# A change to a kernel

A Trainium2 kernel in raw Bass. Each change is traced through the code before it is run; then its result is given, and at the end why.

## The inputs

From the reference program:

~~~python
D_MODEL = 1024
BATCH = 1
SEQ = 512
DEPTH = 2
HEAD_DIM = 64
FOX_HEADS = 6
DIFF_HEADS = 4
DIFF_QK_DIM = 32
DIFF_V_DIM = 64
DSA_HEADS = 6
DSA_KV_DIM = 64
IDX_HEADS = 4
IDX_DIM = 64
DSA_TOPK = 256
ROPE_THETA = 500000.0
ROPE_FRACTION = 4
Q_BLOCK = 128
NORM_EPS = 1e-6
FFN_HIDDEN = -(-8 * D_MODEL // (3 * 256)) * 256
MIX_WIDTH = FOX_HEADS * HEAD_DIM + DIFF_HEADS * DIFF_V_DIM + DSA_HEADS * HEAD_DIM
SPLIT_SIZES = (
    FOX_HEADS * HEAD_DIM,
    FOX_HEADS * HEAD_DIM,
    FOX_HEADS * HEAD_DIM,
    FOX_HEADS,
    DIFF_HEADS * 2 * DIFF_QK_DIM,
    DIFF_HEADS * 2 * DIFF_QK_DIM,
    DIFF_HEADS * DIFF_V_DIM,
    DSA_HEADS * HEAD_DIM,
    DSA_KV_DIM,
    DSA_KV_DIM,
    IDX_HEADS * IDX_DIM,
    IDX_DIM,
    IDX_HEADS,
)
IN_WIDTH = sum(SPLIT_SIZES)
GRID_W = 64
CTX_LEN = 256
ROPE_THETA_2 = 10000.0
A_HEADS = 8
A_KV_HEADS = 2
A_WINDOW = 128
A_BLOCK = 128
B_HEADS = 8
B_Q_LORA = 384
B_KV_LORA = 256
B_NOPE = 64
B_ROPE = 32
B_V = 64
B_BLOCK = 128
def setup_inputs(seed=0):
    out = dict(first_inputs(seed))
    for name, value in second_inputs(seed + 1).items():
        if name != "x":
            out[name + "_2"] = value
    return out
def setup_inputs(seed=0):
    import zlib
    import numpy as np
    out = dict(_drawn_inputs(seed))
    spreads = {}
    factors = {'attn_norm': 4.018,
     'fox_qn': 8.0,
     'fox_kn': 8.0,
     'diff_qn': 8.0,
     'diff_kn': 8.0,
     'diff_lk1': 4.837,
     'diff_lq2': 2.741,
     'diff_subln': 8.0,
     'dsa_qn': 8.0,
     'dsa_kn': 8.0,
     'ffn_norm': 4.813,
     'ctx_2': 3.185,
     'ada_b_2': 8.0,
     'norm_g_2': 8.0,
     'a_sink_2': 8.0,
     'b_q_norm_g_2': 8.0,
     'b_w_uq_2': 5.306,
     'b_kv_norm_g_2': 8.0,
     'c_rpb_2': 8.0}
    for name, (base, spread) in spreads.items():
        noise = np.random.default_rng([zlib.crc32(name.encode()), seed]).standard_normal(out[name].shape)
        drawn = base * np.exp(spread * noise) if base else spread * noise
        out[name] = __import__('jax').numpy.asarray(drawn.astype(out[name].dtype))
    for name, factor in factors.items():
        out[name] = (out[name] * factor).astype(out[name].dtype)
    return out
~~~

## The kernel

This version passes the check below. Parts that the changes do not touch are left out, as marked.

~~~python
from contextlib import ExitStack
import numpy as np
import concourse.bass as bass
from concourse import mybir
F32 = mybir.dt.float32
F32R = mybir.dt.float32r
ALU = mybir.AluOpType
ACT = mybir.ActivationFunctionType
AX = mybir.AxisListType
ds = bass.ds
P = 128
DM = 1024
KD = DM // P
S = 512
# ... lines 15 to 22 left out
NA = NT + NC
# ... lines 24 to 59 left out
def shape_tables():
# ... lines 61 to 71 left out
    col = np.arange(64)
# ... lines 73 to 96 left out
class Base(dict):
    def add(self, counts, times=1):
# ... lines 99 to 105 left out
class Chain:
    def __init__(self, sem):
        self.sem, self.n = sem, 1
    def step(self, ins):
        self.n = self.n + 1
        return ins.then_inc(self.sem, 1)
    def wait(self, e):
        if self.n != 1:
            e.wait_ge(self.sem, self.n)
def build_program(nc, I, consts, out):
    ctx = ExitStack()
    with ctx:
# ... lines 118 to 130 left out
        sink = fixed("sink", [P, 8])
# ... lines 132 to 151 left out
        R = X0 + KD * S * 4
# ... lines 153 to 232 left out
        bias2 = [at(f"bias2_{i}", [P, 2, 16, 64], F32, (R, R2 + 16384)[i]) for i in range(2)]
# ... lines 234 to 263 left out
        TAIL = B1 + 68352
        z_unit = at("z_unit", [P, S], F32, TAIL)
        inv_stage2 = at("inv_stage2", [P, NT, P], F32, TAIL + 2048)
        neg_max2, sums2, sums_inv2, sink_part, max2 = (at(n, [P, 96], F32, TAIL + 4096 + 384 * i) for i, n in enumerate(
            ("neg_max2", "sums2", "sums_inv2", "sink_part", "max2")))
        seed2 = sink_part
        vecs = at("vecs", [127, P], F32, R + 19000 - 19000 % 32)
        pad_rows = at("pad_rows", [CH, 16, 128], F32, PJ_END + 24576)
        ps = ctx.enter_context(nc.psum_tensor("ps", [P, 8, 512], F32))
        flat = ps[:].rearrange("p b c -> p (b c)")
# ... lines 274 to 283 left out
        sig = Signals()
        sig.x_loaded = semaphore("x_loaded")
        sig.x_half0 = semaphore("x_half0")
        sig.x_half1 = semaphore("x_half1")
        sig.consts = semaphore("consts")
        sig.pad_done = semaphore("pad_done")
        sig.pad_store = semaphore("pad_store")
        sig.out_stored = semaphore("out_stored")
        sig.out_scaled = semaphore("out_scaled")
        sig.w_high_done = semaphore("w_high_done")
        sig.w_low_done = semaphore("w_low_done")
        sig.w_used = semaphore("w_used")
        sig.bank_done = semaphore("bank_done")
        sig.evac_act = semaphore("evac_act")
        sig.evac_vec = semaphore("evac_vec")
        sig.sq_ready = semaphore("sq_ready")
        sig.sq_added = semaphore("sq_added")
        sig.ctx_copied = semaphore("ctx_copied")
        sig.gate_scaled = semaphore("gate_scaled")
        sig.silu_scaled = semaphore("silu_scaled")
        sig.sum_step = semaphore("sum_step")
        sig.root_ready = semaphore("root_ready")
        sig.inv_ready = semaphore("inv_ready")
        sig.full_ready = semaphore("full_ready")
        sig.part_high = semaphore("part_high")
        sig.part_low = semaphore("part_low")
        sig.ctx_part = semaphore("ctx_part")
        sig.staged_ready = semaphore("staged_ready")
        sig.qk_bank = semaphore("qk_bank")
        sig.qk_ready = semaphore("qk_ready")
        sig.scores_ready = semaphore("scores_ready")
        sig.max_ready = semaphore("max_ready")
        sig.probs_ready = semaphore("probs_ready")
        sig.probs_turned = semaphore("probs_turned")
        sig.turned_ready = semaphore("turned_ready")
        sig.turned_second = semaphore("turned_second")
        sig.sum_inverse = semaphore("sum_inverse")
        sig.o_ready = semaphore("o_ready")
        sig.o_done = semaphore("o_done")
        sig.eps_ready = semaphore("eps_ready")
        sig.parts_squared = semaphore("parts_squared")
        sig.parts_summed = semaphore("parts_summed")
        sig.parts_rooted = semaphore("parts_rooted")
        sig.parts_ready = semaphore("parts_ready")
        sig.gate_signed = semaphore("gate_signed")
        sig.gate_logs = semaphore("gate_logs")
        sig.gate_ready = semaphore("gate_ready")
        sig.gates_summed = semaphore("gates_summed")
        sig.gate_copied = semaphore("gate_copied")
        sig.gate_low = semaphore("gate_low")
        sig.idx_rotated = semaphore("idx_rotated")
        sig.z_store0 = semaphore("z_store0")
        sig.z_store1 = semaphore("z_store1")
        sig.z_load0 = semaphore("z_load0")
        sig.silu_ready = semaphore("silu_ready")
        sig.prod_ready = semaphore("prod_ready")
        sig.bias_load0 = semaphore("bias_load0")
        sig.bias_load1 = semaphore("bias_load1")
        sig.bias_masked = semaphore("bias_masked")
        sig.pool_prep = semaphore("pool_prep")
        sig.mod_ready = semaphore("mod_ready")
        sig.side_landed = semaphore("side_landed")
        sig.ada_landed0 = semaphore("ada_landed0")
        sig.ada_landed1 = semaphore("ada_landed1")
        sig.ada_half = semaphore("ada_half")
        sig.ada_added = semaphore("ada_added")
        sig.ada_done = semaphore("ada_done")
        sig.ada_taken = semaphore("ada_taken")
        sig.cond_ready = semaphore("cond_ready")
        sig.x_turned = semaphore("x_turned")
        sig.w_gated = semaphore("w_gated")
        sig.gate_stored = semaphore("gate_stored")
        sig.gate_landed = semaphore("gate_landed")
        sig.x_copied = semaphore("x_copied")
        sig.idx_staged = semaphore("idx_staged")
        sig.idx_turned = semaphore("idx_turned")
        sig.idx_copied = semaphore("idx_copied")
        sig.idx_scores = semaphore("idx_scores")
        sig.idx_relu = semaphore("idx_relu")
        sig.idx_used = semaphore("idx_used")
        sig.combined = semaphore("combined")
        sig.inverse_wide = semaphore("inverse_wide")
        sig.qk_high = semaphore("qk_high")
        sig.wide_ready = semaphore("wide_ready")
        sig.o_scaled = semaphore("o_scaled")
        sig.fold_ready = semaphore("fold_ready")
        sig.fold_taken = semaphore("fold_taken")
        sig.pair_squared = semaphore("pair_squared")
        sig.pair_summed = semaphore("pair_summed")
        sig.pair_rooted = semaphore("pair_rooted")
        sig.pair_inverse = semaphore("pair_inverse")
        sig.pair_wide = semaphore("pair_wide")
        sig.pair_done = semaphore("pair_done")
        sig.keep_ready = semaphore("keep_ready")
        sig.half_scored = semaphore("half_scored")
        sig.sink_ready = semaphore("sink_ready")
        sig.sink_exp = semaphore("sink_exp")
        sig.rope_staged = semaphore("rope_staged")
        sig.keys_staged = semaphore("keys_staged")
        sig.pair_staged = semaphore("pair_staged")
# ... lines 384 to 386 left out
            ctx.enter_context(nc.semaphore(n)) for n in ("vec_steps", "act_steps", "pool_steps", "pe_steps", "sp_steps"))
        stands_alone = ctx.enter_context(nc.semaphore("stands_alone"))
        def alone(e):
            e.sem_inc(stands_alone, 1)
# ... lines 391 to 441 left out
        class Product(Stage):
# ... lines 443 to 473 left out
            def spots(self, i, nk):
                tiles = list(self.order())
# ... lines 476 to 557 left out
        class Modulation:
# ... lines 559 to 566 left out
            def multiply(self, e, B, g, half, ch):
# ... lines 568 to 570 left out
                for k in range(4 * half, 4 * half + 4):
                    ch.wait(e)
                    for v in range(2):
                        acc, w, c = ada_acc[:, 2 * (g % 2) + v, :], ada_w[:, k, :], cond[:, k, v:v + 1]
                        if k == 0:
                            ins = e.tensor_scalar(acc, w, c, None, ALU.mult)
                        else:
                            ins = e.scalar_tensor_tensor(out=acc, in0=w, scalar=c, in1=acc, op0=ALU.mult, op1=ALU.add)
# ... lines 579 to 584 left out
            def total(self, e, B, g):
                e.wait_ge(sig.ada_added, B["ada_added"] + g + 1)
                e.wait_ge(sig.ada_taken, B["ada_taken"] + g)
                for m in range(self.SHARE):
                    for v in range(2):
                        mm = e.matmul(ps[:, 7, 2 * m + v:2 * m + v + 1], ada_acc[:, 2 * (g % 2) + v, m * P:(m + 1) * P], ones[:, 0:1],
                                      start=True, stop=True)
                mm.then_inc(sig.ada_done, 1)
# ... lines 593 to 608 left out
        class InProduct(Product):
# ... lines 610 to 696 left out
            scored = [(3, 0, 1), (3, 0, 2), (3, 1, 1), (4, 0, 0), (4, 0, 2), (4, 1, 0)]
# ... lines 698 to 772 left out
            def prepare(self, e, B, L, ch):
# ... lines 774 to 782 left out
                ch.wait(e)
# ... lines 784 to 786 left out
            def gate_signs(self, e, B, ch):
                zf, az, lg, mn = self.gate_fields()
                self.evacuated(e, B, 1)
                ch.wait(e)
                ch.step(e.tensor_tensor(zf, proj[:, :, FF:FF + FH], bc(self.row("fox_fb").unsqueeze(1), [P, NT, FH]), ALU.add))
                ch.wait(e)
                ch.step(e.tensor_scalar(mn, zf, 0.0, None, ALU.min))
                e.scalar_tensor_tensor(out=az, in0=zf, scalar=-1.0, in1=zf, op0=ALU.mult, op1=ALU.max).then_inc(sig.gate_signed, 1)
            def gate_sums(self, e, B, L, ch):
# ... lines 796 to 798 left out
                ch.wait(e)
# ... lines 800 to 802 left out
                ch.wait(e)
# ... lines 804 to 816 left out
            def stage_index(self, e, B, ch):
                for c, heads in ((IQ, IH), (IK, 1)):
                    ins = self.turn(e, ch, proj[:, :, c:c + heads * 64].rearrange("p t (h w) -> p t h w", h=heads), heads, 64)
                    if c == IQ:
                        ins.then_inc(sig.idx_rotated, 1)
# ... lines 822 to 824 left out
                ch.wait(e)
                e.tensor_copy(idx_keys[:].rearrange("p t (c w) -> p t c w", c=2),
                              bc(proj[:, :, IK:IK + 64].unsqueeze(2), [P, NT, 2, 64])).then_inc(sig.idx_staged, 1)
            def sum_squares(self, e, B, p):
# ... lines 829 to 831 left out
                e.reduce_sum(x.table(0), s4, AX.X).then_inc(sig.parts_summed, 1)
            def scale(self, e, B, ch, p):
# ... lines 834 to 836 left out
                ch.wait(e)
                v = x.view()
                ch.step(e.tensor_tensor(v, v, bc(x.table(280).unsqueeze(3), [P, NT, x.heads, x.width]), ALU.mult))
                ch.wait(e)
                for n, (name, c, heads) in enumerate(x.gains):
                    y = x.view(c, heads)
                    ins = e.tensor_tensor(y, y, bc(self.row(name).unsqueeze(1).unsqueeze(1), [P, NT, heads, x.width]), ALU.mult)
                    if x.turn or n < len(x.gains) - 1:
                        ch.step(ins)
                if x.turn:
                    ins = self.turn(e, ch, v, x.heads, x.width)
                ins.then_inc(sig.parts_ready, 1)
            def weigh_index(self, e, B, ch, n):
                t, c = self.rounds[n]
                w, sc = (t + 1) * P, score_tile(t)
                for half in range(2):
                    m, h = 2 * n + half, 2 * c + half
                    e.wait_ge(sig.idx_relu, B["idx_relu"] + m + 1)
                    if m == 0:
                        ch.wait(e)
                    else:
                        e.wait_ge(sig.idx_used, B["idx_used"] + m)
                    add = cst("causal")[:, 512 - w:512] if h == 0 else sc
                    e.scalar_tensor_tensor(out=sc, in0=relu_s[:, m % 4, 0:w], scalar=proj[:, t, IW + h:IW + h + 1],
                                           in1=add, op0=ALU.mult, op1=ALU.add).then_inc(sig.idx_used, 1)
# ... lines 862 to 953 left out
        class AddOut(Evac):
# ... lines 955 to 960 left out
            def vector(self, e, B, L, st, i, ch):
                follow, last = Base(B), self.follow and i == st.groups - 1
                follow.add(st.counts)
                for n, m, t0, nt in st.order():
# ... lines 965 to 967 left out
                    if self.gate is None:
                        e.tensor_tensor(x, ps[:, bank, 0:nt], x, ALU.add).then_inc(sig.evac_vec, 1)
                    else:
                        g = mod[:, self.gate, 16 + k, (0 if t0 == 0 else 1):(1 if t0 == 0 else 2)]
                        e.scalar_tensor_tensor(out=x, in0=ps[:, bank, 0:nt], scalar=g, in1=x, op0=ALU.mult, op1=ALU.add).then_inc(sig.evac_vec, 1)
# ... lines 973 to 997 left out
        class LatentOut(Evac):
            GROUP = (0, 0, 0, 1, 1)
# ... lines 1000 to 1012 left out
            def scalar(self, e, B, L, st, i, ch):
                e.wait_ge(sig.combined, B["combined"])
                for n, m, t0, nt in st.order():
# ... lines 1016 to 1019 left out
                    ins = e.activation(self.squared(c)[:, t0:t0 + nt], src, ACT.Square)
                    if t0:
                        ins.then_inc(sig.sq_ready, 1)
                    e.activation(lat_hi[:, c, t0:t0 + nt], src, ACT.Copy, scale=self.gain(c)).then_inc(sig.part_high, 1)
            def vector(self, e, B, L, st, i, ch):
                ch.wait(e)
# ... lines 1026 to 1030 left out
            def gpsimd(self, e, B, L, st, i, ch):
                n = 0
                for m in range(st.tiles):
                    c = self.k0 + m
                    if self.added(c):
# ... lines 1036 to 1039 left out
                        total = lat_sum[:, self.GROUP[c], :]
                        e.tensor_tensor(total, total, self.squared(c), ALU.add).then_inc(sig.sq_added, 1)
# ... lines 1042 to 1055 left out
        class QueriesUp(Product):
# ... lines 1057 to 1070 left out
            def scalar(self, e, B, L, ch):
                for b, i, odd in self.each(B):
                    self.cuts(e, b, i, odd, cut_high)
                    if i == 0:
                        bank = self.bank(0, 6)
                        e.wait_ge(sig.sum_step, B["sum_step"] + 1)
                        for g, size in enumerate((QL, KVL)):
                            ins = e.activation(lat_inv[:, g, :], ps[:, bank, g * NA:g * NA + NA], ACT.Sqrt, scale=1.0 / size, bias=eps_col[:, 0:1])
                        ins.then_inc(sig.root_ready, 1)
# ... lines 1080 to 1089 left out
        class KeysIn(Product):
# ... lines 1091 to 1093 left out
            def sync(self, e, B, L, ch):
                w = I["ab_in_w_2"][0]
                for j in range(2):
                    e.wait_ge(sig.w_low_done, B["piece"] + j + 1)
                    dst = w_raw[j][:, 0:4 * 288].rearrange("p (k c) -> p k c", k=4)
                    e.dma_start(dst[:, :, 256:288], by_k(w, 4 * j, 4, slice(KR, KR + 32))).then_inc(sig.side_landed, 16)
                    e.wait_ge(sig.side_landed, B["side_landed"] + 16 * (j + 1))
                    e.dma_start(dst[:, :, 0:256], by_k(w, 4 * j, 4, slice(KA, KA + 256))).then_inc(landed[j], 16)
# ... lines 1102 to 1265 left out
        class Gained(Stage):
# ... lines 1267 to 1295 left out
            def gpsimd(self, e, B, L, ch):
                for k in range(1, KD):
# ... lines 1298 to 1300 left out
                    e.tensor_tensor(square_sum[:], square_sum[:], self.squares_[:, k % 2, :], ALU.add).then_inc(sig.sq_added, 1)
# ... lines 1302 to 1312 left out
            def root(self, e, B, dst, src):
                e.wait_ge(sig.sum_step, B["sum_step"] + 1)
                e.activation(dst, src, ACT.Sqrt, scale=1.0 / DM, bias=eps_col[:, 0:1]).then_inc(sig.root_ready, 1)
# ... lines 1316 to 1357 left out
        class WideUnit:
            def __init__(self, kind, group, head, chunk, t0, tiles, q, k, value, q_low=None, k_low=None):
                self.q_low, self.k_low = q_low, k_low
                self.kind, self.group, self.head, self.chunk, self.t0, self.tiles = kind, group, head, chunk, t0, tiles
                self.q, self.k, self.value = q, k, value
                self.cols = len(tiles) * P
        class WidePairs(Stage):
            ORDER = (("H0", 0), ("T1", 0), ("T1", 1), ("H0", 1), ("T1", 2), ("H1", 0), ("H0", 2), ("H1", 1), ("T0", 0), ("H1", 2), ("T0", 1), ("T0", 2))
            def __init__(self, units, turns, first_turn, prologue, o_all, vector_banks, grid=False, lows=()):
                self.units, self.turns, self.first_turn, self.prologue = units, turns, first_turn, prologue
                self.o_all, self.vector_banks, self.grid, self.lows = o_all, vector_banks, grid, lows
                self.probs, self.probs_t = (probs3, probs_t3) if grid else (probs2, probs_t2)
                self.steps = []
                for u, x in enumerate(units):
                    if x.tiles[0][2]:
                        self.steps += [(u, (j,)) for j in range(len(x.tiles))]
                    else:
                        self.steps.append((u, tuple(range(len(x.tiles)))))
                self.col = [0]
                for _, js in self.steps:
                    self.col.append(self.col[-1] + 2 * len(js))
                self.first, self.final = {}, {}
                for s, (u, _) in enumerate(self.steps):
                    self.first.setdefault(u, s)
                    self.final[u] = s
                self.ends = {s: u for u, s in self.final.items()}
                N, U = len(self.steps), len(units)
                self.N, self.U = N, U
                self.mid = {}
                for i, (it, *_) in enumerate(turns):
                    if i >= prologue:
                        self.mid.setdefault(it, []).append(i)
                self.paired = [self.local(s) and units[self.steps[s][0]].kind != "mla" for s in range(N)]
                self.rest = [self.total(s) > 512 * self.banks_of(s) for s in range(N)]
                self.sinks = sum(x.kind == "window" for x in units)
                self.spare, prior = {}, None
                for s in range(-1, N):
                    for event in [("turn", i) for i in self.mid.get(s, [])] + ([("wide", self.ends[s])] if s in self.ends else []):
                        self.spare[event] = prior
# ... lines 1397 to 1410 stand in the diff
                return self.units[self.steps[s][0]]
            def tile(self, s):
                u, js = self.steps[s]
                return self.units[u].tiles[js[0]]
            def local(self, s):
                return self.tile(s)[2] * P
            def keys(self, s):
                return self.local(s) + CTX
            def total(self, s):
                return (self.col[s + 1] - self.col[s]) * self.keys(s)
            def banks_of(self, s):
                return self.vector_banks[self.unit(s).kind]
            def base(self, s):
                return 1536 * (s % 2)
            def start(self, s):
                return self.base(s) + (512 - self.local(s) if self.local(s) else 0)
            def row(self, s, r):
                n = self.keys(s)
                return flat[:, self.start(s) + r * n:self.start(s) + (r + 1) * n]
# ... lines 1430 to 1433 left out
            def firsts(self, s):
                return min(512 * self.banks_of(s), self.total(s))
            def seconds(self, s):
                return sum(self.rest[:s])
# ... lines 1438 to 1441 left out
            def tensor(self, e, B, L, ch):
                def turn(i, bank):
# ... lines 1444 to 1448 left out
                    mm.then_inc(sig.qk_bank, 1)
                def scores(s):
                    u, js = self.steps[s]
                    x = self.units[u]
                    block, lo, nl, mask = self.tile(s)
                    n, w = self.keys(s), nl * P
                    if js[0] == 0:
                        e.wait_ge(sig.qk_ready, B["qk_ready"] + self.first_turn[x.group])
                    if s == 1:
                        e.wait_ge(sig.qk_ready, B["qk_ready"] + self.prologue)
# ... lines 1459 to 1477 left out
                    else:
                        for where, n in self.ORDER:
                            m = int(where[1])
                            if where == "T0" and n == 0:
                                e.wait_ge(sig.half_scored, B["half_scored"] + sum(map(bool, self.paired[:s + 1])))
# ... lines 1483 to 1486 left out
                            if where == "T1" and n == 2:
                                mm.then_inc(sig.half_scored, 1)
# ... lines 1489 to 1491 left out
                    mm.then_inc(sig.scores_ready, 1)
# ... lines 1493 to 1503 left out
                def values(s):
                    u, js = self.steps[s]
# ... lines 1506 to 1510 left out
                    for c, j in enumerate(js):
                        for i in range(nb):
                            for m in range(2):
                                b = (m * len(js) + c) * nb + i
# ... lines 1515 to 1517 left out
                def wide(u):
                    self.spare_bank(e, B, ("wide", u))
                    e.wait_ge(sig.staged_ready, B["staged_ready"] + u + 1)
                    for t in range(len(self.units[u].tiles)):
# ... lines 1522 to 1525 left out
                if not self.grid:
                    keep_warm(e, 6, 4)
                for s in range(-1, self.N + 1):
                    if s == 1:
                        keep_warm(e, 6, 3)
                    if s + 1 < self.N:
                        scores(s + 1)
                    if s == 0:
                        keep_warm(e, 6, 10 if self.grid else 5)
                    if 0 <= s < self.N:
# ... lines 1536 to 1544 left out
                    if s in self.ends:
                        wide(self.ends[s])
            def scalar(self, e, B, L, ch):
                def copy_turned(i, bank):
                    _, g, dst, _, rows_, n, _, kind = self.turns[i]
                    e.wait_ge(sig.qk_bank, B["qk_bank"] + i + 1)
                    if i >= self.prologue and g >= 2:
                        last = max(s for s in range(self.N) if self.unit(s).group == g - 2)
                        e.wait_ge(sig.scores_ready, B["scores_ready"] + last + 1)
                    src = ps[0:rows_, bank, 0:n * P]
                    if kind == "two":
                        src = src.rearrange("p (m b c) -> p m b c", m=2, c=P)
                    else:
                        src = src.rearrange("p (b c) -> p b c", c=P)
# ... lines 1559 to 1571 stand in the diff
                                               bias=neg_max2[:, c:c + 1], accum_out=sums2[:, c:c + 1])
                            if t < tiles - 1:
                                ch.step(ins)
                        ins.then_inc(sig.probs_ready, 1)
                def copy_probs(s):
                    a, b = 512 * self.banks_of(s), self.total(s)
                    e.wait_ge(sig.probs_turned, B["probs_turned"] + 2 * s + 2)
                    if s >= 2:
                        e.wait_ge(sig.o_ready, B["o_ready"] + s - 1)
                    e.activation(self.probs_t[s % 2][:, a:b], flat[:, self.base(s) + a:self.base(s) + b], ACT.Copy).then_inc(sig.turned_second, 1)
                def copy_o(u):
                    x = self.units[u]
                    e.wait_ge(sig.o_ready, B["o_ready"] + self.final[u] + 1)
                    if u:
                        e.wait_ge(sig.o_scaled, B["o_scaled"] + u)
                    e.activation(o_raw2[:, 0:x.cols], ps[:, 6, 0:x.cols], ACT.Copy).then_inc(sig.o_done, 1)
                def sink_exp(u):
                    a, b = self.col[self.first[u]], self.col[self.final[u] + 1]
# ... lines 1590 to 1599 left out
                def load_bias(p):
                    for m in range(2):
                        for half in range(2):
                            e.dma_start(bias2[p % 2][64 * half:64 * half + 64, m, 1:15, :],
# ... lines 1604 to 1609 left out
                if self.grid:
                    load_bias(1)
                for s in range(-1, self.N + 1):
                    if 0 <= s < self.N and self.rest[s]:
                        copy_probs(s)
                    for i in self.mid.get(s, [])[:1]:
                        copy_turned(i, 7)
                    if s + 1 < self.N:
                        exps(s + 1)
                    for i in self.mid.get(s, [])[1:]:
                        copy_turned(i, 7)
                    if s in self.cut_at:
                        p, c = self.cut_at[s]
                        if p >= 2:
                            e.wait_ge(sig.scores_ready, B["scores_ready"] + 4 * (p - 2) + 4)
                        pair_high(e, p, c)
                    if s - 1 in self.ends:
                        copy_o(self.ends[s - 1])
                    if s + 1 in self.ends and self.grid and self.ends[s + 1] + 2 < self.U:
                        load_bias(self.ends[s + 1] + 2)
                    if s - 1 in self.ends and self.ends[s - 1] + 1 < self.U:
                        load_z(self.ends[s - 1] + 1)
                    if s + 1 in self.ends and self.units[self.ends[s + 1]].kind == "window":
                        sink_exp(self.ends[s + 1])
# ... lines 1634 to 1676 stand in the diff
                def invert(u):
                    a, b = self.col[self.first[u]], self.col[self.final[u] + 1]
                    e.wait_ge(sig.probs_ready, B["probs_ready"] + 2 * self.final[u] + 2)
                    if self.units[u].kind == "window":
                        e.wait_ge(sig.sink_exp, B["sink_exp"] + u + 1)
                        ch.step(e.tensor_tensor(sums2[:, a:b], sums2[:, a:b], sink_part[:, a:b], ALU.add))
                        ch.wait(e)
                    ch.step(e.reciprocal(sums_inv2[:, a:b], sums2[:, a:b]))
                    if u:
                        e.wait_ge(sig.inverse_wide, B["inverse_wide"] + u)
                    ch.wait(e)
                    dst = inv_stage2[:, 0:len(self.units[u].tiles), :].rearrange("p t (m d) -> p (t m) d", m=2)
                    e.tensor_copy(dst, bc(sums_inv2[:, a:b].unsqueeze(2), [P, b - a, 64])).then_inc(sig.staged_ready, 1)
                def copy_probs(s):
                    n = self.firsts(s)
                    e.wait_ge(sig.probs_turned, B["probs_turned"] + 2 * s + 1)
                    if s >= 2:
                        e.wait_ge(sig.o_ready, B["o_ready"] + s - 1)
                    e.tensor_copy(self.probs_t[s % 2][:, 0:n], flat[:, self.base(s):self.base(s) + n]).then_inc(sig.turned_ready, 1)
                def low_turned(i, bank):
# ... lines 1697 to 1699 left out
                    if kind == "two":
                        src = src.rearrange("p (m b c) -> p m b c", m=2, c=P)
                        ch.step(e.tensor_tensor(lows[0], src[:, 0], high[:, 0].bitcast(F32), ALU.subtract))
                        e.tensor_tensor(lows[1], src[:, 1], high[:, 1].bitcast(F32), ALU.subtract).then_inc(sig.qk_ready, 1)
                    else:
                        e.tensor_tensor(lows, src.rearrange("p (b c) -> p b c", c=P), high.bitcast(F32), ALU.subtract).then_inc(sig.qk_ready, 1)
# ... lines 1706 to 1708 left out
                def gate_wide(u):
# ... lines 1710 to 1715 left out
                    if self.grid:
                        z = backwards(z)
                        w, i = (y.rearrange("p (r c) -> p r c", c=64) for y in (w, i))
                    e.tensor_tensor(w, i, z, ALU.mult).then_inc(sig.wide_ready, 1)
                if not self.grid:
                    for kv in range(2):
                        key = qkv_a[:, :, 512 + 64 * kv:576 + 64 * kv]
                        e.tensor_copy(key_stage[kv][:].rearrange("p t (c w) -> p t c w", c=2),
                                      bc(key.unsqueeze(2), [P, NA, 2, 64])).then_inc(sig.keys_staged, 1)
                for i in range(self.prologue):
                    low_turned(i, i)
                for s in range(-1, self.N + 1):
                    if self.grid and s == self.N:
                        gate_piece(e, {n: B[n] for n in ("gate_landed", "pair")}, 1, gate_row, 3)
                    if s - 1 in self.ends:
                        gate_wide(self.ends[s - 1])
# ... lines 1732 to 1742 stand in the diff
                        p, c = self.cut_at[s]
                        pair_low(e, B, p, c, 2 * (p - 1) + c + 1)
                    if not self.grid and self.N - 6 <= s < self.N - 2:
                        low_part(s - self.N + 6)
            def gpsimd(self, e, B, L, ch):
                if not self.grid:
                    e.tensor_copy(kvx[:, :, :, 128:160], bc(k_rope.unsqueeze(2), [P, NA, BH, 32])).then_inc(sig.rope_staged, 1)
                else:
                    e.wait_ge(sig.bias_load1, B["bias_load1"] + 64)
                    mask_bias(e, 1)
                for u, x in enumerate(self.units):
                    e.wait_ge(sig.wide_ready, B["wide_ready"] + u + 1)
                    e.wait_ge(sig.o_done, B["o_done"] + u + 1)
                    e.tensor_tensor(self.o_all[:, x.chunk, x.t0:x.t0 + x.cols], o_raw2[:, 0:x.cols], wide2[:, 0:x.cols], ALU.mult).then_inc(sig.o_scaled, 1)
                    p = u + 2
                    if self.grid and p < self.U:
# ... lines 1759 to 1769 left out
        def pair_low(e, B, p, c, n):
            src, high, low = pair_parts(p, c)
            e.wait_ge(sig.qk_high, B["qk_high"] + n)
            e.tensor_tensor(low, src, high.bitcast(F32), ALU.subtract).then_inc(sig.qk_ready, 1)
        class PairAhead(Stage):
            counts = {"qk_high": 2, "qk_ready": 2}
# ... lines 1776 to 1786 left out
        def mask_bias(e, p):
            b = bias2[p % 2][:, :, 1:15, :]
            cm = con[:, CONST_AT["colmask"][0]:CONST_AT["colmask"][1]].unsqueeze(1).unsqueeze(1).to_broadcast([P, 2, 14, 64])
            e.tensor_tensor(b, b, cm, ALU.add).then_inc(sig.bias_masked, 1)
        class BiasAhead(Stage):
            counts = {"bias_load0": 64, "bias_masked": 1}
            aside = True
            def scalar(self, e, B, L, ch):
                for m in range(2):
                    for half in range(2):
                        e.dma_start(bias2[0][64 * half:64 * half + 64, m, 1:15, :], bias_source(m, half)).then_inc(sig.bias_load0, 16)
            def gpsimd(self, e, B, L, ch):
                e.wait_ge(sig.bias_load0, B["bias_load0"] + 64)
# ... lines 1800 to 1807 left out
        class Start(Stage):
# ... lines 1809 to 1814 left out
            def sync(self, e, B, L, ch):
# ... lines 1816 to 1825 left out
                e.dma_start(sink[:], bass.AP(I["a_sink_2"].tensor, 0, [[0, P], [1, 8]])).then_inc(sig.consts, 16)
# ... lines 1827 to 1868 left out
                ch.step(e.tensor_copy(band_r[:, 0:P], cst("before")))
                ch.step(e.tensor_copy(band_r[:, P:3 * P], cst("causal")[:, 256:512]))
            def scalar(self, e, B, L, ch):
                e.dma_start(con[:, 0:P], consts[:, 0:P]).then_inc(sig.x_loaded, 16)
                for name, w in VEC_ROWS:
                    src = I[name]
                    flat = src.rearrange("a b -> (a b)") if len(src.shape) == 2 else src
                    e.dma_start(vecs[VEC_AT[name]:VEC_AT[name] + w, :], flat.rearrange("(k p) -> k p", p=P)).then_inc(sig.x_loaded, 16)
# ... lines 1877 to 1882 left out
        def bc(a, shape):
            return a.to_broadcast(shape)
        def rotate(e, ch, x1, x2, c, s, tmps):
            a, b, c2, d = tmps
            ch.wait(e)
# ... lines 1888 to 1891 left out
            ch.wait(e)
# ... lines 1893 to 1897 left out
        def top_round(e, ch, t):
            ch.wait(e)
            alone(e)
            ch.step(e.max(top8[:], score_tile(t)))
            ch.wait(e)
# ... lines 1903 to 1911 left out
        class CausalPairs(Stage):
# ... lines 1913 to 1915 left out
            def __init__(self):
                self.units, self.turns, self.first_turn = [], [], []
                col = lambda c: (lambda t: proj[:, t, c:c + P])
# ... lines 1919 to 1931 left out
                N, U = len(self.steps), len(self.units)
# ... lines 1933 to 1957 left out
            def final(self, u):
# ... lines 1959 to 1968 left out
            def tensor(self, e, B, L, ch):
                def turn(i):
# ... lines 1971 to 1976 left out
                    mm.then_inc(sig.qk_bank, 1)
                def scores(s):
                    u, t = self.steps[s]
                    x, n = self.units[u], (t + 1) * P
                    if t == 0:
                        e.wait_ge(sig.qk_ready, B["qk_ready"] + self.first_turn[x.group][1])
# ... lines 1983 to 1998 left out
                    mm.then_inc(sig.scores_ready, 1)
# ... lines 2000 to 2059 left out
            def scalar(self, e, B, L, ch):
                def copy_turned(i):
                    _, dst, _, g = self.turns[i]
                    e.wait_ge(sig.qk_bank, B["qk_bank"] + i + 1)
                    if g >= 2:
                        e.wait_ge(sig.scores_ready, B["scores_ready"] + self.first_turn[g - 1][0])
                    e.activation(dst[:], ps[:, 7, :], ACT.Copy).then_inc(sig.qk_ready, 1)
                def exps(s):
                    u, t = self.steps[s]
                    n = (t + 1) * P
                    e.wait_ge(sig.max_ready, B["max_ready"] + s + 1)
                    if s >= 3:
                        e.wait_ge(sig.probs_turned, B["probs_turned"] + s - 2)
                    for m in range(2):
                        c = 2 * s + m
                        ins = e.activation(probs1[s % 3][:, m, 0:n], ps[:, self.bank(s, m), 0:n], ACT.Exp,
                                           bias=neg_max[:, c:c + 1], accum_out=sums[:, c:c + 1])
                        if m == 0:
                            ch.step(ins)
                    ins.then_inc(sig.probs_ready, 1)
                def copy_probs(s):
                    u, t = self.steps[s]
                    n = (t + 1) * P
                    e.wait_ge(sig.probs_turned, B["probs_turned"] + s + 1)
                    if s >= 2:
                        e.wait_ge(sig.o_ready, B["o_ready"] + s - 1)
                    e.activation(probs_t1[s % 2][:, :, 0:n], self.both(s, n), ACT.Copy).then_inc(sig.turned_second, 1)
# ... lines 2087 to 2093 left out
                def copy_o(u):
                    e.wait_ge(sig.o_ready, B["o_ready"] + self.final(u) + 1)
# ... lines 2096 to 2107 left out
                def root():
                    e.wait_ge(sig.pair_summed, B["pair_summed"] + 1)
                    e.activation(pair_root[:], ps[:, 7, 0:16], ACT.Sqrt, scale=1.0 / 64, bias=eps_col[:, 0:1]).then_inc(sig.pair_rooted, 1)
# ... lines 2111 to 2129 left out
            def vector(self, e, B, L, ch):
                def maxima(s):
                    u, t = self.steps[s]
                    e.wait_ge(sig.scores_ready, B["scores_ready"] + s + 1)
                    e.tensor_reduce(out=neg_max[:, 2 * s:2 * s + 2], in_=self.both(s, (t + 1) * P), op=ALU.max, axis=AX.X,
                                    negate=True).then_inc(sig.max_ready, 1)
                def invert(u):
                    s0, s1 = 2 * NT * u, 2 * NT * (u + 1)
                    e.wait_ge(sig.probs_ready, B["probs_ready"] + self.final(u) + 1)
                    ins = e.reciprocal(sums_inv[:, s0:s1], sums[:, s0:s1])
                    if self.units[u].kind == "diff":
                        ch.step(ins)
                        ch.wait(e)
                        second = sums_inv[:, s0:s1].rearrange("p (t m) -> p t m", m=2)[:, :, 1]
                        ins = e.tensor_scalar(second, second, lam[:, 5:6], None, ALU.mult)
                    ins.then_inc(sig.sum_inverse, 1)
                def keep(t):
                    ch.wait(e)
# ... lines 2148 to 2177 left out
            def gpsimd(self, e, B, L, ch):
# ... lines 2179 to 2181 left out
                e.tensor_copy(keys_twice[:].rearrange("p t (c w) -> p t c w", c=2),
                              bc(key.unsqueeze(2), [P, NT, 2, 64])).then_inc(sig.keys_staged, 1)
                def add_halves(u):
# ... lines 2185 to 2188 left out
                    e.tensor_tensor(o_diff[half, n // 2, :], wide1[u % 2][half, :], fold_part[half, :], ALU.add).then_inc(sig.fold_taken, 1)
# ... lines 2190 to 2212 left out
        class ContextIn(Stage):
# ... lines 2214 to 2219 left out
            def rows(self, e, B, ch):
# ... lines 2221 to 2223 left out
                ch.wait(e)
# ... lines 2225 to 2245 left out
        class ModNorm(Stage):
# ... lines 2247 to 2261 left out
            def cut_chunk(self, e, B, k):
                for src, nt, t0, v in self.summed if k else ():
# ... lines 2264 to 2266 left out
                    total = mod_sum[:, t0:t0 + nt]
                    e.tensor_tensor(total, total, self.squared(k, t0, nt), ALU.add).then_inc(sig.sq_added, 1)
            def cut_piece(self, e, B):
                pass
            def scalar(self, e, B, L, ch):
# ... lines 2272 to 2286 left out
                e.activation(mod_inv[:, 0:n], ps[:, self.sum_bank, 0:n], ACT.Sqrt, scale=1.0 / DM, bias=eps_col[:, 0:1]).then_inc(sig.root_ready, 1)
                for k in range(KD):
                    e.wait_ge(sig.full_ready, B["full_ready"] + k + 1)
                    for src, nt, t0, v in self.halves:
                        ins = e.activation(h2_hi[:, k, t0:t0 + nt], mod_full[:, k % 2, t0:t0 + nt], ACT.Identity, bias=self.shift(k, v))
                    ins.then_inc(sig.part_high, 1)
# ... lines 2293 to 2311 left out
            def vector(self, e, B, L, ch):
# ... lines 2313 to 2315 left out
                for a, b in ((0, NT), (NT, NA)):
                    e.tensor_copy(mod_stage[:, a:b, :], bc(mod_inv[:, a:b].unsqueeze(2), [P, b - a, P])).then_inc(sig.staged_ready, 1)
                def full(k):
# ... lines 2319 to 2322 left out
                    for src, nt, t0, v in self.halves:
                        if k == 0:
                            e.wait_ge(sig.inverse_wide, B["inverse_wide"] + v + 1)
                        ins = e.scalar_tensor_tensor(out=mod_full[:, k % 2, t0:t0 + nt], in0=src[:, k, :], scalar=self.gain(k, v),
                                                     in1=ps[:, self.wide_banks[v], 0:nt], op0=ALU.mult, op1=ALU.mult)
                    ins.then_inc(sig.full_ready, 1)
                def low(k):
                    e.wait_ge(sig.part_high, B["part_high"] + k + 1)
                    for src, nt, t0, v in self.halves:
                        ins = e.scalar_tensor_tensor(out=h2_lo[:, k, t0:t0 + nt], in0=mod_full[:, k % 2, t0:t0 + nt], scalar=self.shift(k, v),
                                                     in1=h2_hi[:, k, t0:t0 + nt].bitcast(F32), op0=ALU.add, op1=ALU.subtract)
                    ins.then_inc(sig.part_low, 1)
# ... lines 2335 to 2356 left out
        class Rotary2(Stage):
# ... lines 2358 to 2361 left out
            def vector(self, e, B, L, ch):
                for n, (x, h, pr, f) in enumerate(self.parts):
                    cs, sn = (bc(cst(g + f).rearrange("p (t d) -> p t d", t=NT).unsqueeze(2), [P, NT, h, pr]) for g in ("cos", "sin"))
                    tmps = [self.tmp[:, i, :, 0:h * pr].rearrange("p t (h d) -> p t h d", h=h) for i in range(4)]
                    ins = rotate(e, ch, x[:, :, :, :, 0], x[:, :, :, :, 1], cs, sn, tmps)
# ... lines 2367 to 2382 left out
        class RowsProduct(WideProduct):
# ... lines 2384 to 2405 left out
            def scalar(self, e, B, L, ch):
# ... lines 2407 to 2416 left out
                for t in range(NT):
# ... lines 2418 to 2420 left out
                    e.activation(out_inv[:, t:t + 1], out_sum[:, 2 * t + 1:2 * t + 2], ACT.Sqrt, scale=1.0 / DM,
                                 bias=out_base[:, t:t + 1]).then_inc(sig.root_ready, 1)
# ... lines 2423 to 2565 left out
        grid = WidePairs(*grid_units(), o_all3, {"grid": 1}, grid=True)
# ... lines 2567 to 2618 left out
        def enter(e, B, before, but=()):
            for n in sorted({n for s in before for n, v in s.counts.items() if v and n not in STREAM + but}):
                e.wait_ge(sems[n], B[n])
        def run(e, engine, ch, barrier=True):
# ... lines 2623 to 2707 left out
~~~

## The check

Each version is built for the chip and then run in the instruction-level simulator with its race detector on. The run must end, and the outputs must be finite and agree with the reference within bounds. A version can fail by a data race, a semaphore race, a deadlock, NaN or inf, wrong values, a read of memory that it has not written, or a refusal by the build. The simulator fills memory that was never written with NaN and refuses most reads of bytes that still belong to an earlier tile.

## Change 1, to the kernel above

~~~diff
--- before.py
+++ after.py
@@ -1397,14 +1397,14 @@
                         prior = ("qk_ready" if event[0] == "turn" else "wide_ready", event[1] + 1)
                 self.cut_at = {4 * p - 4 + c: (p, c) for p in range(1, U) for c in range(2)} if grid else {}
                 T = len(turns)
-                self.counts = {"qk_bank": T, "qk_ready": T + len(self.cut_at), "scores_ready": N, "half_scored": sum(map(bool, self.paired)), "max_ready": N,
+                self.counts = {"qk_bank": T, "qk_ready": T + len(self.cut_at), "scores_ready": N, "half_scored": sum(map(bool, self.paired)), "max_ready": 2 * N,
                                "probs_ready": 2 * N, "probs_turned": 2 * N, "turned_ready": N, "turned_second": sum(self.rest), "o_ready": N,
                                "o_done": U, "inverse_wide": U, "wide_ready": U, "o_scaled": U, "staged_ready": U,
                                "qk_high": T + len(self.cut_at), "z_load0": 16 * U, "sink_ready": self.sinks, "sink_exp": self.sinks}
                 if not grid:
                     self.counts.update({"part_high": 4, "part_low": 4})
                 if grid:
-                    self.counts.update({"bias_load0": 64 * (U // 2 - 1), "bias_load1": 64 * (U // 2), "bias_masked": U - 1, "max_ready": 2 * N})
+                    self.counts.update({"bias_load0": 64 * (U // 2 - 1), "bias_load1": 64 * (U // 2), "bias_masked": U - 1})
                 else:
                     self.counts.update({"keys_staged": 2, "rope_staged": 1})
             def unit(self, s):
@@ -1559,13 +1559,10 @@
                     e.activation(dst, src, ACT.Copy).then_inc(sig.qk_high, 1)
                 def exps(s):
                     n, tiles = self.keys(s), len(self.steps[s][1])
-                    if not self.grid:
-                        e.wait_ge(sig.max_ready, B["max_ready"] + s + 1)
                     if s >= 2:
                         e.wait_ge(sig.probs_turned, B["probs_turned"] + 2 * s - 2)
                     for m in range(2):
-                        if self.grid:
-                            e.wait_ge(sig.max_ready, B["max_ready"] + 2 * s + m + 1)
+                        e.wait_ge(sig.max_ready, B["max_ready"] + 2 * s + m + 1)
                         for t in range(tiles):
                             r, c = m * tiles + t, self.col[s] + 2 * t + m
                             ins = e.activation(self.probs[s % 2][:, r * n:(r + 1) * n], self.row(s, r), ACT.Exp,
@@ -1634,43 +1631,38 @@
                     if not self.grid and self.N - 6 <= s < self.N - 2:
                         high_part(s - self.N + 6)
             def vector(self, e, B, L, ch):
-                def maxima(s):
+                def maxima(s, m):
                     x, (u, js) = self.unit(s), self.steps[s]
-                    n, tiles, two = self.keys(s), len(js), slice(self.col[s], self.col[s + 1])
-                    e.wait_ge(sig.scores_ready, B["scores_ready"] + s + 1)
+                    n, tiles, c = self.keys(s), len(js), slice(self.col[s] + m, self.col[s + 1], 2)
+                    if m == 0:
+                        e.wait_ge(sig.scores_ready, B["scores_ready"] + s + 1)
                     if not self.grid:
-                        scored, top, own = flat[:, self.start(s):self.start(s) + self.total(s)], neg_max2[:, two], sink[:, x.head:x.head + 2]
-                        if tiles == 1:
-                            scored, by_head = scored.rearrange("p (m n) -> p m n", m=2), top
-                        else:
-                            scored = scored.rearrange("p (m t n) -> p m t n", m=2, t=tiles)
-                            by_head, top = top.rearrange("p (t m) -> p m t", m=2), top.rearrange("p (t m) -> p t m", m=2)
-                            own = bc(own.unsqueeze(1), [P, tiles, 2])
-                        ins = e.tensor_reduce(out=by_head, in_=scored, op=ALU.max, axis=AX.X, negate=True)
+                        at = self.start(s) + m * tiles * n
+                        ins = e.tensor_reduce(out=neg_max2[:, c], in_=flat[:, at:at + tiles * n].rearrange("p (t n) -> p t n", t=tiles),
+                                              op=ALU.max, axis=AX.X, negate=True)
                         if x.kind == "window":
                             ch.step(ins)
                             ch.wait(e)
-                            ins = e.scalar_tensor_tensor(out=top, in0=own, scalar=-1.0, in1=top, op0=ALU.mult, op1=ALU.min)
+                            ins = e.scalar_tensor_tensor(out=neg_max2[:, c], in0=bc(sink[:, x.head + m:x.head + m + 1], [P, tiles]), scalar=-1.0,
+                                                         in1=neg_max2[:, c], op0=ALU.mult, op1=ALU.min)
                         ins.then_inc(sig.max_ready, 1)
                         return
-                    b = self.base(s)
-                    ch.step(e.tensor_reduce(out=seed2[:, two], in_=flat[:, b + 512:b + 1024].rearrange("p (m n) -> p m n", m=2),
-                                            op=ALU.max, axis=AX.X))
-                    j = js[0]
-                    if j == 0:
-                        e.wait_ge(sig.bias_masked, B["bias_masked"] + u)
+                    b, j, two = self.base(s), js[0], slice(self.col[s], self.col[s + 1])
+                    if m == 0:
+                        ch.step(e.tensor_reduce(out=seed2[:, two], in_=flat[:, b + 512:b + 1024].rearrange("p (m n) -> p m n", m=2),
+                                                op=ALU.max, axis=AX.X))
+                        if j == 0:
+                            e.wait_ge(sig.bias_masked, B["bias_masked"] + u)
+                        ch.wait(e)
+                    a = flat[:, b + 1024 * m:b + 1024 * m + 512]
+                    bias = bias2[u % 2][:, m, 7 - 2 * j:15 - 2 * j, :].rearrange("p r c -> p (r c)")
+                    alone(e)
+                    ch.step(e.tensor_tensor_reduce(a, a, bias, 1.0, seed2[:, c], ALU.add, ALU.max, max2[:, c]))
                     ch.wait(e)
-                    for m in range(2):
-                        a = flat[:, b + 1024 * m:b + 1024 * m + 512]
-                        bias = bias2[u % 2][:, m, 7 - 2 * j:15 - 2 * j, :].rearrange("p r c -> p (r c)")
-                        c = slice(2 * s + m, 2 * s + m + 1)
-                        alone(e)
-                        ch.step(e.tensor_tensor_reduce(a, a, bias, 1.0, seed2[:, c], ALU.add, ALU.max, max2[:, c]))
-                        ch.wait(e)
-                        e.tensor_scalar(neg_max2[:, c], max2[:, c], -1.0, None, ALU.mult).then_inc(sig.max_ready, 1)
+                    e.tensor_scalar(neg_max2[:, c], max2[:, c], -1.0, None, ALU.mult).then_inc(sig.max_ready, 1)
                 def sink_in(u):
                     x, a, b = self.units[u], self.col[self.first[u]], self.col[self.final[u] + 1]
-                    e.wait_ge(sig.max_ready, B["max_ready"] + self.final[u] + 1)
+                    e.wait_ge(sig.max_ready, B["max_ready"] + 2 * self.final[u] + 2)
                     view = lambda t: t[:, a:b].rearrange("p (t m) -> p t m", m=2)
                     e.tensor_tensor(view(sink_part), view(neg_max2), bc(sink[:, x.head:x.head + 2].unsqueeze(1), [P, len(x.tiles), 2]),
                                     ALU.add).then_inc(sig.sink_ready, 1)
@@ -1732,11 +1724,13 @@
                     if s in self.ends:
                         invert(self.ends[s])
                     if s + 1 < self.N:
-                        maxima(s + 1)
+                        maxima(s + 1, 0)
+                    if 0 <= s < self.N:
+                        copy_probs(s)
+                    if s + 1 < self.N:
+                        maxima(s + 1, 1)
                     if s + 1 in self.ends and self.units[self.ends[s + 1]].kind == "window":
                         sink_in(self.ends[s + 1])
-                    if 0 <= s < self.N:
-                        copy_probs(s)
                     for i in self.mid.get(s, []):
                         low_turned(i, 7)
                     if s in self.cut_at:
~~~

### Trace

1. The hunks in order.
 - `counts["max_ready"]` becomes `2 * N` for both kinds of WidePairs, and the grid override goes.
 - `exps(s)` always waits `2 * s + m + 1` inside the m loop.
 - `maxima(s, m)` handles one head. It touches `neg_max2`, `seed2`, `max2`, `sink`, `bias2` and the PSUM banks of `base(s)`.
 - `sink_in` waits `2 * self.final[u] + 2`.
 - In the vector loop `copy_probs(s)` moves between `maxima(s + 1, 0)` and `maxima(s + 1, 1)`; `sink_in` follows the second.

2. Is the count of `max_ready` right? Outside the grid each call ends with one `ins.then_inc(sig.max_ready, 1)`, so step 0 gives 1 and 2, step 5 gives 11 and 12, and step N-1 gives 2N-1 and 2N. The grid gives one per call from the final `tensor_scalar`. `exps` waits 1, 2 at s=0, 11, 12 at s=5, and 2N at the end. `counts` agrees. All increments come from the Vector queue, which the Trainium skill (PSUM, "Engine vs sequencer instructions") describes as strict FIFO, so head 0's value cannot be met by head 1's increment.

3. Do the columns match? `slice(col[s] + m, col[s + 1], 2)` with two tiles and col[s]=10 gives 10, 12 for m=0 and 11, 13 for m=1. `exps` uses `col[s] + 2 * t + m`, the same four. With one tile there is one column. In the grid col[s]=2s, so the slice yields 2s+m alone, as `c` did before.

4. Do the PSUM ranges match? `at = start + m * tiles * n`, length `tiles * n`, viewed as (t n). `exps` reads `row(s, m * tiles + t)` at `start + r * n`. These are equal. The output [P, tiles] fits the reduction over n. The sink broadcast is [P,1] to [P,tiles], with in1 and out the same shape. Operands are one PSUM input for the reduce and SBUF for the combine; both are legal on Vector.

5. Is the same-engine read after write covered? The window case has `ch.step(ins)`, `ch.wait(e)` before the combine in each half. In the grid, `seed2[:, two]` is stepped and waited at m=0 before either head's reduce; m=1 reads a seed already waited on. `max2` is stepped and waited before the negation in each half. `bias_masked` is waited at m=0 when j is 0, ahead of both halves. Covered.

6. Does `sink_in` see both halves? It waits for `2 * final + 2`, the total after the last head, and stands after `maxima(s + 1, 1)`. At final=3 it waits 8. Yes.

7. Can the moved `copy_probs(s)` block for ever? It waits `probs_turned` 2s+1, which needs the probabilities of step s, which need `max_ready` 2s+2, given in the preceding iteration. At s=0 that is max_ready 2, issued at s=-1. For s >= 2 it waits `o_ready` s-1, from values(s-2). Scores of s+1 were already required for `maxima(s + 1, 0)`. `exps(s + 1)` m=1 waits 2s+4, given after this copy; the copy itself does not need it. No cycle among the printed lines. Whether a left-out Tensor line waits on `max_ready` cannot be read.

8. What does releasing head 0 early allow? After max_ready 2s+1 the Scalar engine may run head 0's Exp while Vector still has `maxima(s, 1)` ahead. The question is which banks the two touch.
 Grid: local is 512, so start=base and n=768. Head 0's Exp reads base..base+767, bank 0 and half of bank 1. Vector's head 1 works on `b + 1024`..`b + 1535`, bank 2. The bank 1 seeds for both heads were read before the first release. No shared bank.

9. Non-grid unit without local keys: n=256 and start=base. With two tiles head 0 has base..base+511 and head 1 base+512..base+1023. Separate banks.

10. Non-grid unit with local keys: it has one tile per step (`(u, (j,))`). `start = base + 512 - local`, `n = local + 256`. Row 0 ends at base+512-local+local+256 = base+768 for any local. With local=256: row 0 is base+256..base+767, banks 0 and 1; row 1 is base+768..base+1279, banks 1 and 2. With local=384: row 0 starts at 128 and ends at 767, row 1 runs 768..1407. The boundary always falls in the middle of bank 1, on all 128 partitions.
 So head 0's Exp reads bank 1 columns 0..255 while head 1's reduce reads bank 1 from column 256. Before the change one reduce covered both heads ahead of the single `max_ready`, so Exp always came after it.

11. Does anything order those two? Exp(s, 0) waits `2 * s + 1` and an older `probs_turned`. `maxima(s, 1)` waits nothing from Scalar for this step; its `scores_ready` wait is under m == 0. `copy_probs(s - 1)` between them waits on PE's turning of step s-1, not on Exp(s, 0). At s=0 there is no copy at all (`0 <= s` fails at s=-1), so reduce(0, 1) is issued straight behind head 0's work, just as Exp(0, 0) is released. Nothing closes it.

12. Is read against read harmful? The Trainium skill (PSUM, "PSUM bank collisions") says every pairing of two different engines on one bank and quadrant collides, Scalar read with Vector read included, even at disjoint columns, and colliding readers mostly get wrong data. The surrounding code fits that rule: the two `copy_probs` split at `512 * banks_of`, a bank edge, and the grid form keeps heads in banks 0/1 and 2.

13. Weighing. Counts, columns, chains and progress close. The remaining fault is the unordered Scalar and Vector access to bank 1 (bank 4 for odd steps) in each non-grid step with local keys. The forecast is a reported bank conflict; the doubt is whether the checker counts two reads as one.

Verdict before the run: it fails with a data race (chance of passing: 30 in 100).

### Result

The version failed with a data race.

~~~text
PsumBankConflict: PSUM bank conflict (core 0): Activation READ(ps) and the earlier DVE READ(ps) both use PSUM bank 1, partitions 0-31, and nothing orders them: the earlier instruction is DVE instruction #1151 and engine Activation is only synchronized with DVE instructions through #1150.
Prior Instruction I-6538 : DVE TensorReduce out=[dt.float32@neg_max2_195_set+1:[[96, 128], [2, 1]]] in=[dt.float32@ps_set+768:[[4096, 128], [512, 1], [1, 512]]] op=AluOpType.max axis=AxisListType.X negate=True  update:S[vec_steps]++1
Current Instruction I-2640 : ACT Activation wait:S[max_ready]>=97 out=[dt.float32@probs2_0_170_set:[[1536, 128], [1, 512]], dt.float32@sums2_196_set:[[96, 128], [1, 1]]] in=[dt.float32@ps_set+256:[[4096, 128], [1, 512]], dt.float32@neg_max2_195_set:[[96, 128], [1, 1]], 1, 0] func=ActivationFunctionType.Exp  update:S[probs_ready]++1
~~~

## Trying a fix

Steps 10 and 11 found it: DVE #1151 is `maxima(0, 1)` reading `ps+768`, Activation's Exp for head 0 reads `ps+256`, both in bank 1, and `max_ready>=97` covers only head 0. Exp must await both maxima where the heads' boundary falls inside a bank.

~~~diff
--- before.py
+++ after.py
@@ -1563,5 +1563,6 @@
                         e.wait_ge(sig.probs_turned, B["probs_turned"] + 2 * s - 2)
                     for m in range(2):
-                        e.wait_ge(sig.max_ready, B["max_ready"] + 2 * s + m + 1)
+                        shared = not self.grid and (self.start(s) + self.total(s) // 2) % 512 > 0
+                        e.wait_ge(sig.max_ready, B["max_ready"] + 2 * s + (2 if shared else m + 1))
                         for t in range(tiles):
                             r, c = m * tiles + t, self.col[s] + 2 * t + m
~~~

With local keys the boundary is `base + 768`, so head 0's Exp waits for `2 * s + 2` and follows both reduces. Two tiles without local keys meet at a bank edge and keep the early release, as does the grid. Totals are unchanged. The longer wait needs `copy_probs(s - 1)`, whose probabilities come from the preceding step, so no cycle appears. A left-out Tensor wait tied to the old count or order is the remaining risk. Chance of passing: 84 in 100.

The patched version passed the check.

The run confirms that the added wait closes the bank conflict and that no deadlock or second fault shows; it was not run on a chip. The patch cures the fault. Steps with local keys give up the early release of head 0, while the grid and steps without local keys keep it. "both in bank 1" is loose: Exp's range, columns 256 to 767, begins in bank 0. The try's "must await both maxima where the heads' boundary falls inside a bank" holds outside the grid only: the grid's boundary, `base + 768`, is inside a bank too, but there Vector has finished with that bank before head 0 is released. The risk in left-out Tensor lines did not appear in the run. Laying out head 1's row from a bank edge is another place to mend, untried; with the `local=384` of step 10 a row of 640 columns from `base + 1024` would run past the 1536 columns of the step.

## Why change 1 failed

The Trainium skill's PSUM page gives the rule: a Scalar read and a Vector read of one bank and quadrant at the same time collide, even at disjoint columns, and colliding readers mostly get wrong data. Before the change, outside the grid, one reduce covered both heads ahead of a single increment of `max_ready`, so each Exp came after it. A chip would be harmed when the two reads overlap in time.

The trace in hindsight. The verdict before the run was right. Steps 10 and 11 decided it, and step 12 gave the rule. The doubt in step 13, whether two reads count as a conflict, is settled: the message prints READ against READ. Bank 4 for odd steps follows from `1536 * (s % 2)` but was not reported. Step 7 left open whether a left-out Tensor line waits on `max_ready`; the patched version keeps the moved `copy_probs` and passed, which settles the deadlock doubt in the simulator. One remark in step 12 is false: the grid form does not keep the heads in banks 0/1 and 2, since head 1's row is base+768..base+1535 and takes half of bank 1. What keeps the grid safe is step 8's point, that Vector has finished with bank 1 before head 0 is released.

To carry over. When one completion signal over a PSUM region is split per part, check whether two parts share a 2 KiB bank in the same 32-partition quadrant. If they do, the engine released early can meet there the engine that still has the other part to access, and even two reads at disjoint columns collide when they overlap in time. The split is safe where the other engine has finished with the shared bank before the release, as in the grid.
